# A change to a kernel

A Trainium2 kernel in Tile. Each change is traced through the code before it is run; then its result is given, and at the end why.

## The inputs

From the reference program:

~~~python
D_MODEL = 1024
BATCH = 1
SEQ = 256
DEPTH = 1
HEAD_DIM = 64
N_HEADS_DIL = 8
N_HEADS_MOBA = 8
N_HEADS_SELF = N_HEADS_DIL + N_HEADS_MOBA
DIL_WIDTH = N_HEADS_DIL * HEAD_DIM
MOBA_WIDTH = N_HEADS_MOBA * HEAD_DIM
MIX_WIDTH = DIL_WIDTH + MOBA_WIDTH
DILATION_PAIRS = ((128, 1), (512, 4), (2048, 16))
MOBA_BLOCK = 256
MOBA_TOPK = 3
MOBA_QCHUNK = 16
N_BUCKETS = 32
MAX_DISTANCE = 2048
N_MEM = 256
N_HEADS_MEM = 4
HEAD_DIM_MEM = D_MODEL // N_HEADS_MEM
D_FF = 2816
CONV_WIDTH = 3
EPS = 1e-6
NEG_INF = -1e30
DEPTH_2 = 2
GRID_W = 64
CTX_LEN = 256
GLA_HEADS = 4
GLA_DK = 64
GLA_DV = 128
GLA_QK = GLA_HEADS * GLA_DK
GLA_V = GLA_HEADS * GLA_DV
GLA_RANK = 16
GLA_TAU = 16.0
GLA_CHUNK = 64
MLA_HEADS = 4
MLA_D_NOPE = 128
MLA_D_ROPE = 64
MLA_D_V = 128
MLA_D_CQ = 384
MLA_D_CKV = 128
MLA_SCALE = (MLA_D_NOPE + MLA_D_ROPE) ** -0.5
NA_HEADS = 16
NA_HEAD_DIM = 64
NA_KH = 8
NA_KW = 16
ROPE_BASE = 10000.0
Q_BLOCK = 128
N_EVEN = (DEPTH_2 + 1) // 2
N_ODD = DEPTH_2 // 2
def setup_inputs(seed=0):
    out = dict(first_inputs(seed))
    for name, value in second_inputs(seed + 1).items():
        if name != "x":
            out[name + "_2"] = value
    return out
def setup_inputs(seed=0):
    import zlib
    import numpy as np
    out = dict(_drawn_inputs(seed))
    spreads = {}
    factors = {'g_out_dil': 4.93,
     'g_out_moba': 4.853,
     'g_cross': 8.0,
     'g_mem': 8.0,
     'g_ffn': 4.575,
     'conv_b': 6.712,
     'gla_norm_g_2': 8.0,
     'mla_q_norm_g_2': 8.0,
     'mla_kv_norm_g_2': 8.0,
     'na_rpb_2': 5.12}
    for name, (base, spread) in spreads.items():
        noise = np.random.default_rng([zlib.crc32(name.encode()), seed]).standard_normal(out[name].shape)
        drawn = base * np.exp(spread * noise) if base else spread * noise
        out[name] = __import__('jax').numpy.asarray(drawn.astype(out[name].dtype))
    for name, factor in factors.items():
        out[name] = (out[name] * factor).astype(out[name].dtype)
    return out
~~~

## The kernel

This version passes the check below. Parts that the changes do not touch are left out, as marked.

~~~python
import math
from contextlib import ExitStack
import numpy as np
import concourse.bass as bass
import concourse.tile as tile
from concourse import mybir
from concourse._compat import with_exitstack
F32 = mybir.dt.float32
F32R = mybir.dt.float32r
AF = mybir.ActivationFunctionType
OP = mybir.AluOpType
AX = mybir.AxisListType
PSUM = bass.MemoryType.PSUM
DRAM = bass.MemoryType.DRAM
P = 128
D = 1024
KD = D // P
S = 256
# ... lines 19 to 22 left out
ALPHA = 4 ** 0.25
MLA_SCALE = 192 ** -0.5
NST = 4
AHEAD = 400
EVAC = 150
GLA_LEVELS = (64, 32, 16, 8, 4, 2, 1)
# ... lines 29 to 48 left out
    rot = np.zeros((P, P), f)
# ... lines 50 to 55 left out
    cos = np.repeat(np.cos(ang).T.astype(f), 2, axis=0)
    sin = np.repeat(np.sin(ang).T.astype(f), 2, axis=0)
    c["rope"] = np.concatenate([rot, np.tile(cos, (2, 1)), np.tile(sin, (2, 1))], axis=1)
# ... lines 59 to 78 left out
    kf, kb, qf, qb, mk = [], [], [], [], []
    for s in GLA_LEVELS:
        same = (tp // s) == (tt // s)
# ... lines 82 to 96 left out
class Net:
# ... lines 98 to 106 left out
    def pool(self, stack, name, bufs=1, **kw):
        kw.setdefault("reuse_waits", "tile")
        return stack.enter_context(self.tc.tile_pool(name=name, bufs=bufs, **kw))
    def t(self, pool, shape, tag, dt=F32, bufs=None):
        kw = {} if bufs is None else {"bufs": bufs}
        return pool.tile(shape, dt, name=self.nm(tag), tag=tag, **kw)
    def pd(self):
        return self.t(self.psd, [P, 512], "d", bufs=4)
    def pm(self):
        return self.t(self.psm, [P, 512], "m", bufs=2)
    def po(self, alt=False):
        return self.t(self.psm, [P, 512], "a" if alt else "o", bufs=1)
    def setup(self):
        nc, ctx = self.nc, self.ctx
        self.su = ExitStack()
        self.cp = self.pool(ctx, "cp")
        self.wst = self.pool(ctx, "wst")
        self.whl = self.pool(ctx, "whl")
        self.tmp = self.pool(ctx, "tmp", bufs=2)
# ... lines 126 to 135 left out
        self.ident, self.flip = (idt[:, i * P:(i + 1) * P] for i in range(2))
# ... lines 137 to 143 left out
        self.ones = {}
        ones = self.t(cp, [P, 4], "ones")
# ... lines 146 to 148 left out
        self.mods = [self.t(cp, [P, 72, 2], f"mods{l}") for l in range(2)]
# ... lines 150 to 154 left out
    def v(self, name, i, n=1):
        o = _VOFF[name] + i
        return self.vec[:, o:o + n]
# ... lines 158 to 160 left out
        st = self.t(self.wst, [P, 1024], "st", bufs=NST)
        hi = self.t(self.whl, [P, 1024], "hi", F32R, bufs=3)
        lo = self.t(self.whl, [P, 1024], "lo", F32R, bufs=3)
# ... lines 164 to 172 left out
        for k0 in range(0, kc, step):
# ... lines 174 to 181 left out
        nc.tensor.matmul(ps, lhi, rhi, start=first, stop=False)
        nc.tensor.matmul(ps, lhi, rlo, start=False, stop=False)
        nc.tensor.matmul(ps, llo, rhi, start=False, stop=last)
    def feat(self, w, kc, c0, blocks, x, T0, T1):
        ps = [self.pd() for _ in blocks]
        ncols = sum(blocks)
        for k0, (hi, lo) in self.units(w, kc, c0, ncols):
            o = 0
            for p, m in zip(ps, blocks):
                for k in range(hi.shape[1]):
                    self.mm3(p[:m, :T1 - T0], (hi[:, k, o:o + m], lo[:, k, o:o + m]),
                             (x[0][k0 + k][:, T0:T1], x[1][k0 + k][:, T0:T1]), k0 + k == 0, k0 + k == kc - 1)
                o += m
        return ps
    def toks(self, w, kc, c0, ncols, x, nt, t0=0):
        ps = [self.pd() for _ in range(nt)]
        for k0, (hi, lo) in self.units(w, kc, c0, ncols):
            for t, p in enumerate(ps, t0):
                for k in range(hi.shape[1]):
                    self.mm3(p[:, :ncols], tuple(x[i][k0 + k][:, t * P:(t + 1) * P] for i in range(2)),
                             (hi[:, k], lo[:, k]), k0 + k == 0, k0 + k == kc - 1)
        return ps
    def hilo(self, pool, n, T, tag):
        r = []
        for part in ("hi", "lo"):
            t = self.t(pool, [P, n, T], tag + part, F32R)
            r.append([t[:, c, :] for c in range(n)])
        return tuple(r)
    def split(self, hi, lo, src):
        self.nc.scalar.copy(hi, src)
        self.nc.vector.tensor_sub(lo, src, hi.bitcast(F32))
    def colsum(self, accs, n, T):
        nc = self.nc
        ps = self.pm()
# ... lines 216 to 220 left out
    def spread(self, col, T):
        nc = self.nc
        ps = self.pm()
        for i in range(T // P):
            nc.tensor.matmul(ps[:, i * P:(i + 1) * P], col[:, i:i + 1].to_broadcast([P, P]), self.ident,
                             start=True, stop=True)
        return ps
    def rsqrt_cols(self, ps, n, mul=None):
        nc = self.nc
        c = self.t(self.tmp, [P, 16], "rc")
        nc.vector.tensor_scalar(c[:, :n], ps[:, :n], EPS, None, op0=OP.add)
        r = self.t(self.tmp, [P, 16], "rr")
        nc.gpsimd.tensor_tensor(r[:, :n], c[:, :n], self.half[:, :n], op=OP.pow)
        if mul is not None:
            nc.gpsimd.tensor_scalar(r[:, :n], r[:, :n], mul, None, op0=OP.mult)
        return r
# ... lines 237 to 250 left out
    def rms(self, chunks, n, T, mul=None):
        r = self.rsqrt_cols(self.colsum(self.sumsq(chunks, T), n, T), T // P, mul)
        return self.spread(r, T)
    def rms_apply(self, chunks, n, T, gains, his, los):
        rs = self.rms(chunks, n, T)
        for z, g, hi, lo in zip(chunks, gains, his, los):
            u = self.t(self.tmp, [P, S], "u", bufs=3)
            self.nc.vector.scalar_tensor_tensor(u[:, :T], z, g, rs[:, :T], op0=OP.mult, op1=OP.mult)
            self.split(hi, lo, u[:, :T])
# ... lines 260 to 262 left out
        acc = self.t(self.tmp, [P, S], "acc", bufs=3)
# ... lines 264 to 270 left out
        rs = self.rms(z, 1024, S)
# ... lines 272 to 276 left out
    def modulate(self, l, j, s, t0, chunks=range(KD)):
# ... lines 278 to 321 left out
        ps = self.po(True)
# ... lines 323 to 341 left out
    def need(self, l, r):
        while self.ada_rows <= 9 * l + r:
            self.late += 1
            self.fill(1)
    def softmax(self, pool, ps, nh, w, pp=None, act=False, pitch=None):
        nc = self.nc
        psv = ps[:, :nh * (pitch or w)].rearrange("p (h w) -> p h w", h=nh)[:, :, :w]
        nmx = self.t(pool, [P, 2], "nmx", bufs=4)
        nc.vector.tensor_reduce(nmx[:, :nh], psv, axis=AX.X, op=OP.max, negate=True)
        p = self.t(pool, [P, 512], "p", bufs=3) if pp is None else self.t(pp[0], [P, 512], pp[1])
        pv = p[:, :nh * w].rearrange("p (h w) -> p h w", h=nh)
        den = self.t(pool, [P, 2], "den", bufs=4)
        for h in range(nh):
            nc.scalar.activation(pv[:, h], psv[:, h], AF.Exp, bias=nmx[:, h:h + 1], scale=1.0,
                                 accum_out=den[:, h:h + 1])
        rd = self.t(pool, [P, 2], "rd", bufs=4)
        nc.vector.reciprocal(rd[:, :nh], den[:, :nh])
        for h in range(nh):
            if act:
                nc.scalar.activation(pv[:, h], pv[:, h], AF.Copy, scale=rd[:, h:h + 1])
            else:
                nc.gpsimd.tensor_scalar(pv[:, h], pv[:, h], rd[:, h:h + 1], None, op0=OP.mult)
        return pv
# ... lines 365 to 381 left out
    def block1(self):
# ... lines 383 to 388 left out
        with ExitStack() as mm:
# ... lines 390 to 395 left out
            with ExitStack() as st:
                mp = self.pool(st, "mp1", side="right")
# ... lines 398 to 419 left out
    def mix1(self, mp, u, y, g, dv, pts):
        nc, w = self.nc, self.a["w_in"]
        half, i = divmod(g, 2)
        c0 = half * 1536 + i * 256
        tab = self.t(mp, [P, 2, 4, S], "tab", bufs=2)
        for it in range(2):
            src = bass.AP(tensor=dv.tensor, offset=dv.offset + 4 * g * 512 + P * it, ap=[[1, P], [512, 4], [1, S]])
# ... lines 427 to 430 left out
        for n, ps in enumerate(self.feat(w, 8, c0, (P, P), u, 0, S)):
            self.put_q(q, n, ps)
        for n, ps in enumerate(self.feat(w, 8, c0 + 512, (P, P), u, 0, S)):
            self.put_k(k, n, ps, 0, S)
        for t, ps in enumerate(self.toks(w, 8, c0 + 1024, 256, u, 2)):
            self.put_v(v[:, t], ps)
        for n in range(2):
            po = self.po(n == 1)
            pt = pts[n]
            for it in range(2):
# ... lines 441 to 447 left out
                ptp = self.pm()
# ... lines 449 to 453 left out
                src = ptp[:, :2 * nj * P].rearrange("p (h j i) -> p h j i", h=2, j=nj)
                hi, lo = (x.rearrange("p (h j) i -> p h j i", h=2)[:, :, :nj, it * P:(it + 1) * P] for x in pt)
# ... lines 456 to 474 left out
    def mem1(self, mp, u, mu, h, uh, ul, km, vm):
# ... lines 476 to 483 left out
        for hd in range(4):
            pt = self.t(mp, [P, 2, S], "ptm", bufs=2)
            ptp = self.pm()
# ... lines 487 to 496 left out
            po = self.po()
# ... lines 498 to 507 left out
    def ffn1(self, mp, u, h, uh, ul):
        nc, a = self.nc, self.a
        hh = self.hilo(mp, KF, S, "h")
# ... lines 511 to 514 left out
        for j in range(11):
            sg = []
            for n, ps in enumerate(self.feat(a["w_gate"], 8, j * 256, (P, P), u, 0, S)):
                c = 2 * j + n
                cv = self.t(self.tmp, [P, 512], "hf")[:, :S]
                nc.scalar.activation(cv, ps[:, :S], AF.Identity, bias=self.v("conv_b", c),
                                     scale=self.v("conv_w", 44 + c))
# ... lines 522 to 536 left out
        rs = self.rms(h, 1024, S, mul=ALPHA)
        for c in range(KD):
            nc.vector.scalar_tensor_tensor(h[c], h[c], self.v("g_final", c), rs[:, :S], op0=OP.mult, op1=OP.mult)
            self.modulate(0, 0, 0, 0, (c,))
    @urgent
    def glu(self, hh, c, s, ps, t0, t1):
        T = t1 - t0
        f = self.t(self.tmp, [P, 512], "hf")
        self.nc.vector.tensor_mul(f[:, :T], s[:, :T], ps[:, :T])
        self.split(hh[0][c][:, t0:t1], hh[1][c][:, t0:t1], f[:, :T])
    def swiglu(self, l, which, order, after, rate=0):
# ... lines 548 to 550 left out
        T = len(order) * S
        parts = [(s * S, (s + 1) * S) for s in order]
        u = self.u
        with ExitStack() as st:
            hp = self.pool(st, "hp")
            hh = self.hilo(hp, KF, T, "h")
            for j, t0, t1 in [(j, *p) for p in parts for j in range(2)] + [(j, 0, T) for j in range(2, 11)]:
                self.rate = rate if j > 1 else 0
                sg = []
                for n, ps in enumerate(self.feat(win, 8, j * 256, (P, P), u, t0, t1)):
                    s = self.t(self.tmp, [P, 512], "sg")
                    nc.scalar.activation(s[:, :t1 - t0], ps[:, :t1 - t0], AF.Silu)
                    sg.append(s)
                for n, ps in enumerate(self.feat(win, 8, DFF + j * 256, (P, P), u, t0, t1)):
                    self.glu(hh, 2 * j + n, sg[n], ps, t0, t1)
            self.rate = 0
            self.need(l, 8 if which == 2 else 2)
            for g, t0, t1 in [(g, 0, T) for g in range(2)] + [(g, *p) for p in sorted(parts) for g in (2, 3)]:
                for n, ps in enumerate(self.feat(wout, KF, g * 256, (P, P), hh, t0, t1)):
                    self.gated_add(ps, 2 * g + n, self.hg[l][:, j3 // 2, 2 * g + n, :], t0, t1)
                if g == 3:
                    after(t0 // S)
    @urgent
    def gated_add(self, ps, c, gate, t0, t1):
        for s in range(t0 // S, t1 // S):
# ... lines 576 to 589 stand in the diff
            self.modulate(l, j, s, s * S)
        return after
# ... lines 592 to 598 stand in the diff
        def emit(c, z, rs):
            o = self.t(self.tmp, [P, S], "u", bufs=3)
            self.nc.vector.tensor_mul(o, z, rs)
            self.nc.sync.dma_start(ov[:, c, :], o)
        self.swiglu(1, 2, (0,), lambda s: self.post_ln(0, emit))
        self.su.close()
    def even(self, after):
# ... lines 606 to 713 stand in the diff
            nc.scalar.activation(ab, ps, AF.Abs)
            nc.scalar.activation(ab, ab, AF.Exp, scale=-1.0)
# ... lines 716 to 791 stand in the diff
                    f0 = kq * n1 + c0
                    b0 = (2 + kq) * n1 + c0
                    nc.tensor.matmul(ps[:, :n], ghi[:, t, fsl], cr[:, f0:f0 + n], start=True, stop=False)
# ... lines 795 to 801 stand in the diff
                nc.tensor.matmul(ps[:, i * 256:(i + 1) * 256], ghi[:, t, sl], cr[:, x0:x0 + 256],
# ... lines 803 to 822 stand in the diff
            for hh in range(2):
                r = slice(64 * hh, 64 * hh + 64)
                halves = []
                for b in range(2):
# ... lines 827 to 849 stand in the diff
                    r = slice(64 * hh, 64 * hh + 64)
# ... lines 851 to 886 stand in the diff
        src = ps[:, S - 1::-1]
        for hh in range(2):
            r, o = slice(64 * hh, 64 * hh + 64), slice(64 - 64 * hh, P - 64 * hh)
            t = q[:, 2 * n + hh]
            for d in (r, o):
                nc.scalar.activation(t[d, 0], src[r], AF.Copy, scale=0.125)
                nc.vector.scalar_tensor_tensor(t[d, 1], src[r], 0.125, t[r, 0].bitcast(F32),
                                               op0=OP.mult, op1=OP.subtract)
    @urgent
    def put_k(self, k, n, ps, t0, t1):
        for hh in range(2):
            r, o = slice(64 * hh, 64 * hh + 64), slice(64 - 64 * hh, P - 64 * hh)
            t = k[:, 2 * n + hh, t0:t1]
            self.nc.scalar.copy(t[r], ps[r, :t1 - t0])
            self.nc.vector.tensor_sub(t[o], ps[r, :t1 - t0], t[r].bitcast(F32))
    @urgent
    def put_v(self, v, ps):
        src = ps[:, :256].rearrange("p (a b y) -> p a b y", b=2, y=64)
        dst = v.rearrange("p (a s) y -> p a s y", s=4)
        hi = dst[:, :, 0:4:3, :]
        self.nc.scalar.copy(hi, src)
        self.nc.vector.tensor_sub(dst[:, :, 1:3, :], src, hi.bitcast(F32))
    def scores(self, ps, q, k, hd, it, T, first=True, last=True):
        for x in range(2):
            self.nc.tensor.matmul(ps, q[:, hd, x, it * P:(it + 1) * P], k[:, hd, :T], start=first and x == 0,
                                  stop=last and x == 1)
    def put_p(self, pt, it, ptp):
        src = ptp.rearrange("p (j i) -> p j i", j=4)
        hi, lo = (x[:, :, it * P:(it + 1) * P] for x in pt)
        self.nc.scalar.copy(hi, src)
        self.nc.vector.tensor_sub(lo, src, hi.bitcast(F32))
    def pv(self, po, v, hd, pt, js):
        o = (hd % 2) * S
        for i, j in enumerate(js):
            for x in range(2):
                self.nc.tensor.matmul(po[:, o:o + S], v[:, i, 2 * hd:2 * hd + 2, :], pt[x][:, j, :],
# ... lines 923 to 926 left out
        for hh in range(2):
# ... lines 928 to 938 left out
    def na_table(self, tab, mk, g):
        nc = self.nc
        dv = self.drpb
        for it in range(2):
            for h in range(0, 4, 2):
                st = self.t(self.wst, [P, 1024], "st", bufs=NST)
                for rr in range(2):
                    src = bass.AP(tensor=dv.tensor, offset=dv.offset + (4 * g + h) * 896 + (2 * it + rr) * 128,
# ... lines 947 to 951 left out
    def odd(self, after):
# ... lines 953 to 955 left out
        with ExitStack() as st:
            mp = self.pool(st, "na", side="right")
            mk = self.t(mp, [P, 64], "namask")
# ... lines 959 to 970 left out
            for g in range(4):
                k = self.t(mp, [P, 4, 512], "k", F32R, bufs=2)
                v = self.t(mp, [P, 4, 8, 64], "v", F32R, bufs=2)
                tab = self.t(mp, [P, 2, 4, S], "tab", bufs=2)
# ... lines 975 to 984 left out
                self.na_table(tab, mk, g)
                if g == 3:
                    for c in range(6):
                        self.split(u[0][c][:, :S], u[1][c][:, :S], y[:, c])
                for n in range(2):
                    po = self.po(n == 1)
                    for hh in range(2):
                        hd = 2 * n + hh
                        pt = [self.t(mp, [P, 4, S], "pt" + x, F32R, bufs=2) for x in "hl"]
                        for it in range(2):
                            ps = self.pd() if g == 3 else self.pm()
                            self.scores(ps, q, k, hd, it, 512)
                            nc.vector.tensor_add(ps[:, :S], ps[:, :S], tab[:, it, hd])
                            p = self.softmax(mp, ps, 1, 512, (self.tmp, "hf" if it else "sg"), act=True)
                            ptp = self.pm()
                            for jt in range(4):
                                nc.tensor.transpose(ptp[:, jt * P:(jt + 1) * P], p[:, 0, jt * P:(jt + 1) * P],
                                                    self.ident)
                            self.put_p(pt, it, ptp)
                        self.pv(po, v, hd, pt, range(4))
                    c = 2 * g + n
                    if g < 3:
                        self.put_o(y[:, c], po)
                    else:
# ... lines 1009 to 1015 stand in the diff
    net.setup()
    net.block1()
    net.block2()
_RAW = ["w_in", "w_out", "w_q_mem", "w_kv_mem", "w_o_mem", "w_gate", "w_up", "w_down", "even_w_in_2",
        "gla_wg2_f_2", "gla_bg_f_2", "gla_wg2_b_2", "gla_bg_b_2", "mla_w_uq_2", "mla_w_ukv_2", "even_w_out_2",
        "na_w_in_2", "na_rpb_2", "na_w_out_2"]
_STACKED = ["ada_w_2", "ffn1_w_in_2", "ffn1_w_out_2", "ffn2_w_in_2", "ffn2_w_out_2"]
def layout(inputs):
    g = {k: np.asarray(v) for k, v in inputs.items()}
    arr = {}
    for n in ("x", "mem", "ctx_2"):
        arr[n] = np.ascontiguousarray(g[n][0].T)
    arr["vecs"] = np.ascontiguousarray(
        np.concatenate([g[n].reshape(-1, P).T for n, _ in _VECS], axis=1))
    arr["rel_bias"] = np.ascontiguousarray(g["rel_bias"].T)
    for n in _RAW:
        v = g[n]
        arr[n] = np.ascontiguousarray(v if n.startswith("gla_bg") else v[0])
    for n in _STACKED:
        arr[n] = np.ascontiguousarray(g[n])
    q = arr["mla_w_uq_2"].reshape(384, 2, 2, 192)
    arr["mla_w_uq_2"] = np.ascontiguousarray(
        np.concatenate([q[..., :128].reshape(384, 2, 256), q[..., 128:].reshape(384, 2, 128)], axis=2).reshape(384, 768))
    kv = arr["mla_w_ukv_2"].reshape(128, 4, 256)
    arr["mla_w_ukv_2"] = np.ascontiguousarray(
        np.concatenate([kv[..., :128].reshape(128, 512), kv[..., 128:].reshape(128, 512)], axis=1))
    arr.update(shape_constants())
    return arr
def kernel(**inputs):
# ... lines 1045 to 1050 left out
    for name, v in layout(inputs).items():
# ... lines 1052 to 1058 left out
~~~

## The check

Each version is built for the chip and then run in the instruction-level simulator with its race detector on. The run must end, and the outputs must be finite and agree with the reference within bounds. A version can fail by a data race, a semaphore race, a deadlock, NaN or inf, wrong values, a read of memory that it has not written, or a refusal by the build. The simulator fills memory that was never written with NaN and refuses most reads of bytes that still belong to an earlier tile. Tile gives a tile its slot at its first write; tiles of one tag take their slots in the order in which the code first writes them, while other ready work may be reordered; a deadlock over slots is found when the kernel is built.

## Change 1, to the kernel above

~~~diff
--- before.py
+++ after.py
@@ -576,14 +576,10 @@
             z = self.res[:, c, s * S:(s + 1) * S]
             self.nc.vector.scalar_tensor_tensor(z, ps[:, s * S - t0:(s + 1) * S - t0], gate[:, s:s + 1], z,
                                                 op0=OP.mult, op1=OP.add)
-    def mix_proj(self, l, w, x, ns, after):
-        self.need(l, 5)
-        for s in range(ns):
-            for g in range(4):
-                for n, ps in enumerate(self.feat(w, 8, g * 256, (P, P), x, s * S, (s + 1) * S)):
-                    c = 2 * g + n
-                    self.gated_add(ps, c, self.mods[l][:, 40 + c, :], s * S, (s + 1) * S)
-            after(s)
+    def mix_group(self, l, w, x, s, g):
+        for n, ps in enumerate(self.feat(w, 8, g * 256, (P, P), x, s * S, (s + 1) * S)):
+            c = 2 * g + n
+            self.gated_add(ps, c, self.mods[l][:, 40 + c, :], s * S, (s + 1) * S)
     def then(self, l, j):
         def after(s):
             self.post_ln(s * S)
@@ -592,7 +588,7 @@
     def block2(self):
         self.swiglu(0, 1, (1, 0), self.then(0, 1), 1.1)
         self.even(self.then(0, 2))
-        self.swiglu(0, 2, (0, 1), self.then(1, 0), 1.0)
+        self.swiglu(0, 2, (1, 0), self.then(1, 0), 1.0)
         self.swiglu(1, 1, (0, 1), self.then(1, 1), 1.0)
         self.odd(self.then(1, 2))
         ov = self.out.rearrange("(k p) t -> p k t", p=P)
@@ -606,108 +602,101 @@
         nc, a = self.nc, self.a
         w = a["even_w_in_2"]
         u = self.u
-        with ExitStack() as st:
-            gp = self.pool(st, "gp", side="right")
-            ghi = self.t(gp, [P, 4, 512], "ghi", F32R)
-            glo = self.t(gp, [P, 4, 512], "glo", F32R)
-            qg = self.t(gp, [P, 2, 512], "qg")
-            kg = self.t(gp, [P, 2, 512], "kg")
-            vg = self.t(gp, [P, 4, 512], "vg")
-            rg = self.t(gp, [P, 4, 512], "rg")
-            ym = self.hilo(gp, 4, 512, "ym")
+        with ExitStack() as s0:
+            go = self.pool(s0, "go", side="right")
+            rg = self.t(go, [P, 4, 512], "rg")
+            o = self.t(go, [P, 4, 512], "o")
+            mo = self.pool(s0, "mo", side="right")
+            qn = self.t(mo, [P, 4, 512], "qn")
+            qr = self.t(mo, [P, 2, 512], "qr")
+            kn = self.t(mo, [P, 4, 512], "kn")
+            kr = self.t(mo, [P, 512], "kr")
+            vl = self.t(mo, [P, 4, 512], "vl")
             with ExitStack() as s1:
-                l1 = self.pool(s1, "lat1", side="right")
-                lr = self.t(l1, [33, 512], "lr")
-                nc.vector.memset(lr[32:33, :], 1.0)
-                cq = self.t(l1, [P, 3, 512], "cq")
-                ckv = self.t(l1, [P, 512], "ckv")
-                kr1 = self.t(l1, [64, 512], "kr1")
-                for s in range(2):
+                gp = self.pool(s1, "gp", side="right")
+                ghi = self.t(gp, [P, 4, 512], "ghi", F32R)
+                glo = self.t(gp, [P, 4, 512], "glo", F32R)
+                qg = self.t(gp, [P, 2, 512], "qg")
+                kg = self.t(gp, [P, 2, 512], "kg")
+                vg = self.t(gp, [P, 4, 512], "vg")
+                with ExitStack() as s2:
+                    l1 = self.pool(s2, "lat1", side="right")
+                    lk = self.t(l1, [P, 512], "lk")
+                    nc.vector.memset(lk[32:33, :], 1.0)
+                    cq = self.t(l1, [P, 3, 512], "cq")
+                    ckv = self.t(l1, [P, 512], "ckv")
+                    for s in range(2):
+                        for i in range(2):
+                            for t, ps in enumerate(self.toks(w, 8, 512 + i * 256, 256, u, 2, 2 * s), 2 * s):
+                                nc.vector.tensor_copy(vg[:, t, i * 256:(i + 1) * 256], ps[:, :256])
+                    ps = self.feat(w, 8, 1536, (32, P), u, 0, 512)
+                    nc.scalar.copy(lk[:32, :], ps[0][:32, :])
+                    nc.scalar.copy(cq[:, 0, :], ps[1])
+                    self.gates(lk, ghi, glo)
+                    for n, ps in enumerate(self.feat(w, 8, 1696, (P, P), u, 0, 512)):
+                        nc.scalar.copy(cq[:, 1 + n, :], ps)
+                    ps = self.feat(w, 8, 1952, (P, 64), u, 0, 512)
+                    nc.scalar.copy(ckv, ps[0])
+                    nc.scalar.copy(lk[64:, :], ps[1][:64])
+                    self.latent_norm(lk, cq, ckv, kr)
+                    for n, ps in enumerate(self.feat(w, 8, 0, (P, P), u, 0, 512)):
+                        nc.scalar.activation(qg[:, n, :], ps, AF.Copy, scale=0.125)
+                    for n, ps in enumerate(self.feat(w, 8, 256, (P, P), u, 0, 512)):
+                        nc.scalar.copy(kg[:, n, :], ps)
                     for i in range(2):
-                        for t, ps in enumerate(self.toks(w, 8, 512 + i * 256, 256, u, 2, 2 * s), 2 * s):
-                            nc.vector.tensor_copy(vg[:, t, i * 256:(i + 1) * 256], ps[:, :256])
-                    for i in range(2):
-                        for n, ps in enumerate(self.feat(w, 8, 1024 + i * 256, (P, P), u, s * S, (s + 1) * S)):
-                            nc.scalar.activation(rg[:, 2 * i + n, s * S:(s + 1) * S], ps[:, :S], AF.Silu)
-                ps = self.feat(w, 8, 1536, (32, P), u, 0, 512)
-                nc.scalar.copy(lr[:32, :], ps[0][:32, :])
-                nc.scalar.copy(cq[:, 0, :], ps[1])
-                for n, ps in enumerate(self.feat(w, 8, 1696, (P, P), u, 0, 512)):
-                    nc.scalar.copy(cq[:, 1 + n, :], ps)
-                ps = self.feat(w, 8, 1952, (P, 64), u, 0, 512)
-                nc.scalar.copy(ckv, ps[0])
-                nc.scalar.copy(kr1, ps[1][:64])
-                for n, ps in enumerate(self.feat(w, 8, 0, (P, P), u, 0, 512)):
-                    nc.scalar.activation(qg[:, n, :], ps, AF.Copy, scale=0.125)
-                for n, ps in enumerate(self.feat(w, 8, 256, (P, P), u, 0, 512)):
-                    nc.scalar.copy(kg[:, n, :], ps)
-                self.su.close()
-                mo = self.pool(s1, "mla")
-                qn = self.t(mo, [P, 4, 512], "qn")
-                qr = self.t(mo, [P, 4, 512], "qr")
-                nc.gpsimd.memset(qr, 0.0)
-                kn = self.t(mo, [P, 4, 512], "kn")
-                kr = self.t(mo, [P, 512], "kr")
-                vl = self.t(mo, [P, 4, 512], "vl")
-                with ExitStack() as s2:
-                    lp = self.pool(s2, "lat")
-                    self.even_latent(lp, lr, cq, ckv, kr1, qn, qr, kn, kr, vl, ghi, glo)
-                with ExitStack() as s2:
-                    mp = self.pool(s2, "mlaw")
-                    self.mla(mp, ym, qn, qr, kn, kr, vl)
-            with ExitStack() as gs:
-                yg = self.gla(gs, qg, kg, vg, rg, ghi, glo)
-                self.mix_proj(0, a["even_w_out_2"], (yg[0] + ym[0], yg[1] + ym[1]), 2, after)
-    def rope_rot(self, lp, rope, src, dst_parts):
-        nc = self.nc
+                        for n, ps in enumerate(self.feat(w, 8, 1024 + i * 256, (P, P), u, 0, 512)):
+                            nc.scalar.activation(rg[:, 2 * i + n, :], ps, AF.Silu)
+                    self.su.close()
+                    gc = self.pool(s1, "glac")
+                    cr = self.gla_consts(gc)
+                    with ExitStack() as s3:
+                        self.latent_proj(self.pool(s3, "lat"), cq, ckv, qn, qr, kn, vl)
+                self.gla_core(self.pool(s1, "glaw"), cr, o, qg, kg, vg, ghi, glo)
+            yp = self.pool(s0, "yp", side="right")
+            ym = self.hilo(yp, 4, 512, "ym")
+            yg = self.hilo(yp, 4, 512, "yg")
+            with ExitStack() as s2:
+                mp = self.pool(s2, "mlaw")
+                for hd in range(4):
+                    self.mla(mp, 1, hd, ym, qn, qr, kn, kr, vl)
+                self.gla_norm(1, o, rg, yg)
+                self.gla_norm(0, o, rg, yg)
+                x = yg[0] + ym[0], yg[1] + ym[1]
+                self.need(0, 5)
+                for g in range(4):
+                    self.mla(mp, 0, g, ym, qn, qr, kn, kr, vl)
+                    self.mix_group(0, a["even_w_out_2"], x, 1, g)
+            self.su = ExitStack()
+            self.u = self.hilo(self.pool(self.su, "u2"), KD, 512, "u")
+            after(1)
+            for g in range(4):
+                self.mix_group(0, a["even_w_out_2"], x, 0, g)
+            after(0)
+    def rope_table(self):
+        st = self.t(self.wst, [P, 1024], "st", bufs=NST)
+        self.nc.sync.dma_start(st[:, :640], self.a["rope"])
+        return st[:, :P], st[:, P:P + S], st[:, P + S:P + 2 * S]
+    def rope_rot(self, rope, src, dst):
+        nc = self.nc
+        rot, cos, sin = rope
         ps = self.pm()
-        nc.tensor.matmul(ps[:, :S], rope[:, :P], src[:, :S], start=True, stop=True)
+        nc.tensor.matmul(ps[:, :S], rot, src[:, :S], start=True, stop=True)
         t1 = self.t(self.tmp, [P, S], "u", bufs=3)
-        nc.vector.tensor_mul(t1, src[:, :S], rope[:, P:P + S])
+        nc.vector.tensor_mul(t1, src[:, :S], cos)
         t2 = self.t(self.tmp, [P, S], "u", bufs=3)
-        nc.vector.tensor_mul(t2, ps[:, :S], rope[:, P + S:P + 2 * S])
-        for rows, dst in dst_parts:
-            nc.vector.tensor_add(dst[:, :S], t1[rows], t2[rows])
-            nc.vector.tensor_copy(dst[:, S:512], src[rows, S:512])
-    def even_latent(self, lp, lr, cq, ckv, kr1, qn, qr, kn, kr, vl, ghi, glo):
+        nc.vector.tensor_mul(t2, ps[:, :S], sin)
+        nc.vector.tensor_add(dst[:, :S], t1, t2)
+        nc.vector.tensor_copy(dst[:, S:512], src[:, S:512])
+    def gates(self, lk, ghi, glo):
         nc, a = self.nc, self.a
-        rope = self.t(lp, [P, 640], "rope")
-        nc.sync.dma_start(rope, a["rope"])
-        ps = self.pm()
-        for i in range(2):
-            nc.tensor.matmul(ps[64 * i:64 * i + 64], self.ident[:64, :64], kr1, start=True, stop=True)
-        krf = self.t(self.tmp, [P, 512], "hf")
-        nc.scalar.copy(krf, ps)
-        self.rope_rot(lp, rope, krf, [(slice(0, P), kr)])
-        cqs = self.hilo(lp, 3, 512, "cq")
-        cks = self.hilo(lp, 1, 512, "ck")
-        for s in range(2):
-            ts = slice(s * S, (s + 1) * S)
-            self.rms_apply([cq[:, i, ts] for i in range(3)], 384, S,
-                           [self.v("mla_q_norm_g_2", i) for i in range(3)],
-                           [c[:, ts] for c in cqs[0]], [c[:, ts] for c in cqs[1]])
-            self.rms_apply([ckv[:, ts]], 128, S, [self.v("mla_kv_norm_g_2", 0)],
-                           [cks[0][0][:, ts]], [cks[1][0][:, ts]])
-        for i in range(2):
-            ps = self.feat(a["mla_w_uq_2"], 3, i * 384, (P, P, P), cqs, 0, 512)
-            for n in range(2):
-                nc.scalar.activation(qn[:, 2 * i + n, :], ps[n], AF.Copy, scale=MLA_SCALE)
-            qf = self.t(self.tmp, [P, 512], "hf")
-            nc.scalar.activation(qf, ps[2], AF.Copy, scale=MLA_SCALE)
-            self.rope_rot(lp, rope, qf, [(slice(64 * n, 64 * n + 64), qr[64 * n:64 * n + 64, 2 * i + n, :])
-                                         for n in range(2)])
-        for hd, ps in enumerate(self.feat(a["mla_w_ukv_2"], 1, 0, (P, P, P, P), cks, 0, 512)):
-            nc.scalar.copy(kn[:, hd, :], ps)
-        for t, ps in enumerate(self.toks(a["mla_w_ukv_2"], 1, 512, 512, cks, 4)):
-            nc.vector.tensor_copy(vl[:, t, :], ps)
-        wg = self.t(lp, [33, 512], "wg")
-        nc.gpsimd.memset(wg, 0.0)
+        wg = self.t(self.wst, [P, 1024], "st", bufs=NST)
+        nc.gpsimd.memset(wg[:33, :512], 0.0)
         for i, f in enumerate("fb"):
             nc.sync.dma_start(wg[16 * i:16 * i + 16, 256 * i:256 * i + 256], a[f"gla_wg2_{f}_2"])
             nc.sync.dma_start(wg[32:33, 256 * i:256 * i + 256], a[f"gla_bg_{f}_2"])
-        for t in range(4):
+        for t in (2, 3, 0, 1):
             ps = self.pm()
-            nc.tensor.matmul(ps, lr[:, t * P:(t + 1) * P], wg, start=True, stop=True)
+            nc.tensor.matmul(ps, lk[:33, t * P:(t + 1) * P], wg[:33, :512], start=True, stop=True)
             zn = self.t(self.tmp, [P, 512], "hf")
             nc.vector.tensor_scalar(zn, ps, 0.0, 1.0 / 16, op0=OP.min, op1=OP.mult)
             ab = self.t(self.tmp, [P, 512], "sg")
@@ -716,76 +705,109 @@
             nc.scalar.activation(ab, ab, AF.Ln, bias=1.0)
             nc.vector.scalar_tensor_tensor(zn, ab, -1.0 / 16, zn, op0=OP.mult, op1=OP.add)
             self.split(ghi[:, t, :], glo[:, t, :], zn)
-    def mla(self, mp, ym, qn, qr, kn, kr, vl):
-        nc = self.nc
+    def latent_norm(self, lk, cq, ckv, kr):
+        nc = self.nc
+        rope = self.rope_table()
+        ps = self.pm()
+        for i in range(2):
+            nc.tensor.matmul(ps[64 * i:64 * i + 64], self.ident[64:, 64:], lk[64:, :], start=True, stop=True)
+        krf = self.t(self.tmp, [P, 512], "hf")
+        nc.scalar.copy(krf, ps)
+        self.rope_rot(rope, krf, kr)
         for s in range(2):
-            k0, nk = (0, 4) if s == 0 else (2, 2)
-            w = nk * P
-            ks = slice(k0 * P, k0 * P + w)
-            for hd in range(4):
-                pt = self.t(mp, [P, 4, S], "pt", bufs=3)
-                for it in range(2):
-                    i0 = s * S + it * P
-                    ps = self.pd()
-                    nc.tensor.matmul(ps[:, :w], qn[:, hd, i0:i0 + P], kn[:, hd, ks], start=True, stop=False)
-                    nc.tensor.matmul(ps[:, :w], qr[:, hd, i0:i0 + P], kr[:, ks], start=False, stop=True)
-                    p = self.softmax(mp, ps, 1, w, act=True)
-                    ptp = self.pm()
-                    for jt in range(nk):
-                        nc.tensor.transpose(ptp[:, jt * P:(jt + 1) * P], p[:, 0, jt * P:(jt + 1) * P], self.ident)
-                    nc.vector.tensor_copy(pt[:, :nk, it * P:(it + 1) * P],
-                                          ptp[:, :w].rearrange("p (j i) -> p j i", j=nk))
-                po = self.po()
-                for jt in range(nk):
-                    nc.tensor.matmul(po[:, :S], vl[:, k0 + jt, hd * P:(hd + 1) * P], pt[:, jt, :],
-                                     start=(jt == 0), stop=(jt == nk - 1))
-                f = self.t(self.tmp, [P, S], "u", bufs=3)
-                nc.vector.tensor_copy(f, po[:, :S])
-                self.split(ym[0][hd][:, s * S:(s + 1) * S], ym[1][hd][:, s * S:(s + 1) * S], f)
-    def gla(self, gs, qg, kg, vg, rg, ghi, glo):
+            ts = slice(s * S, (s + 1) * S)
+            for chunks, n, name in (([cq[:, i, ts] for i in range(3)], 384, "mla_q_norm_g_2"),
+                                    ([ckv[:, ts]], 128, "mla_kv_norm_g_2")):
+                rs = self.rms(chunks, n, S)
+                for i, z in enumerate(chunks):
+                    nc.vector.scalar_tensor_tensor(z, z, self.v(name, i), rs[:, :S], op0=OP.mult, op1=OP.mult)
+    def latent_proj(self, lp, cq, ckv, qn, qr, kn, vl):
         nc, a = self.nc, self.a
+        cqs = self.hilo(lp, 3, 512, "cq")
+        cks = self.hilo(lp, 1, 512, "ck")
+        for i in range(3):
+            self.split(cqs[0][i], cqs[1][i], cq[:, i, :])
+        self.split(cks[0][0], cks[1][0], ckv)
+        rope = self.rope_table()
+        for i in range(2):
+            ps = self.feat(a["mla_w_uq_2"], 3, i * 384, (P, P, P), cqs, 0, 512)
+            qf = self.t(self.tmp, [P, 512], "hf")
+            nc.scalar.activation(qf, ps[2], AF.Copy, scale=MLA_SCALE)
+            for n in range(2):
+                nc.scalar.activation(qn[:, 2 * i + n, :], ps[n], AF.Copy, scale=MLA_SCALE)
+            self.rope_rot(rope, qf, qr[:, i, :])
+        for hd, ps in enumerate(self.feat(a["mla_w_ukv_2"], 1, 0, (P, P, P, P), cks, 0, 512)):
+            nc.scalar.copy(kn[:, hd, :], ps)
+        for t, ps in enumerate(self.toks(a["mla_w_ukv_2"], 1, 512, 512, cks, 4)):
+            nc.vector.tensor_copy(vl[:, t, :], ps)
+    def mla(self, mp, s, hd, ym, qn, qr, kn, kr, vl):
+        nc = self.nc
+        k0, nk = (0, 4) if s == 0 else (2, 2)
+        w = nk * P
+        ks = slice(k0 * P, k0 * P + w)
+        r = slice(64 * (hd % 2), 64 * (hd % 2) + 64)
+        pt = self.t(mp, [P, 4, S], "pt", bufs=2)
+        for it in range(2):
+            i0 = s * S + it * P
+            ps = self.pd()
+            nc.tensor.matmul(ps[:, :w], qn[:, hd, i0:i0 + P], kn[:, hd, ks], start=True, stop=False)
+            nc.tensor.matmul(ps[:, :w], qr[r, hd // 2, i0:i0 + P], kr[r, ks], start=False, stop=True)
+            p = self.softmax(mp, ps, 1, w, act=True)
+            ptp = self.pm()
+            for jt in range(nk):
+                nc.tensor.transpose(ptp[:, jt * P:(jt + 1) * P], p[:, 0, jt * P:(jt + 1) * P], self.ident)
+            nc.vector.tensor_copy(pt[:, :nk, it * P:(it + 1) * P],
+                                  ptp[:, :w].rearrange("p (j i) -> p j i", j=nk))
+        po = self.po(hd % 2 == 1)
+        for jt in range(nk):
+            nc.tensor.matmul(po[:, :S], vl[:, k0 + jt, hd * P:(hd + 1) * P], pt[:, jt, :],
+                             start=(jt == 0), stop=(jt == nk - 1))
+        f = self.t(self.tmp, [P, S], "u", bufs=3)
+        nc.vector.tensor_copy(f, po[:, :S])
+        self.split(ym[0][hd][:, s * S:(s + 1) * S], ym[1][hd][:, s * S:(s + 1) * S], f)
+    def gla_norm(self, s, o, rg, yg):
+        nc = self.nc
+        ts = slice(s * S, (s + 1) * S)
+        cps = self.pm()
+        for hd in range(4):
+            q = self.t(self.tmp, [P, S], "acc", bufs=3)
+            nc.scalar.activation(q, o[:, hd, ts], AF.Square)
+            for t in range(2):
+                nc.tensor.matmul(cps[:, hd * 2 + t:hd * 2 + t + 1], q[:, t * P:(t + 1) * P], self.ones[128],
+                                 start=True, stop=True)
+        r = self.rsqrt_cols(cps, 8)
+        for hd in range(4):
+            rb = self.spread(r[:, hd * 2:hd * 2 + 2], S)
+            f = self.t(self.tmp, [P, S], "u", bufs=3)
+            nc.vector.scalar_tensor_tensor(f, o[:, hd, ts], self.v("gla_norm_g_2", 0), rb[:, :S],
+                                           op0=OP.mult, op1=OP.mult)
+            nc.vector.tensor_mul(f, f, rg[:, hd, ts])
+            self.split(yg[0][hd][:, ts], yg[1][hd][:, ts], f)
+    def gla_consts(self, gc):
+        nc = self.nc
+        n = 4 * len(GLA_LEVELS) * P + 512
+        cr = self.t(gc, [P, n], "cm", F32R)
+        for c0 in range(0, n, 1024):
+            st = self.t(self.wst, [P, 1024], "st", bufs=NST)
+            nc.sync.dma_start(st, self.a["gla_c"][:, c0:c0 + 1024])
+            nc.scalar.copy(cr[:, c0:c0 + 1024], st)
+        return cr
+    def gla_core(self, gw, cr, o, qg, kg, vg, ghi, glo):
+        nc = self.nc
         L = len(GLA_LEVELS)
         n1 = L * P
-        go = self.pool(gs, "glao", side="right")
-        o = self.t(go, [P, 4, 512], "o")
-        with ExitStack() as st:
-            self.gla_core(self.pool(st, "glaw"), L, n1, o, qg, kg, vg, ghi, glo)
-        yg = self.hilo(self.pool(gs, "glay", side="right"), 4, 512, "yg")
-        self.su = ExitStack()
-        self.u = self.hilo(self.pool(self.su, "u2"), KD, 512, "u")
-        cps = self.pm()
-        for hd in range(4):
-            q = self.t(self.tmp, [P, 512], "sg")
-            nc.scalar.activation(q, o[:, hd, :], AF.Square)
-            for t in range(4):
-                nc.tensor.matmul(cps[:, hd * 4 + t:hd * 4 + t + 1], q[:, t * P:(t + 1) * P], self.ones[128],
-                                 start=True, stop=True)
-        r = self.rsqrt_cols(cps, 16)
-        for hd in range(4):
-            rb = self.spread(r[:, hd * 4:hd * 4 + 4], 512)
-            f = self.t(self.tmp, [P, 512], "hf")
-            nc.vector.scalar_tensor_tensor(f, o[:, hd, :], self.v("gla_norm_g_2", 0), rb, op0=OP.mult, op1=OP.mult)
-            nc.vector.tensor_mul(f, f, rg[:, hd, :])
-            self.split(yg[0][hd], yg[1][hd], f)
-        return yg
-    def gla_core(self, gw, L, n1, o, qg, kg, vg, ghi, glo):
-        nc, a = self.nc, self.a
-        cr = self.t(gw, [P, 4 * n1 + 512], "cm", F32R)
-        for c0 in range(0, 4 * n1 + 512, 1024):
-            st = self.t(self.wst, [P, 1024], "st", bufs=NST)
-            nc.sync.dma_start(st, a["gla_c"][:, c0:c0 + 1024])
-            nc.scalar.copy(cr[:, c0:c0 + 1024], st)
         mk = self.t(gw, [P, 8, P], "mk")
-        nc.sync.dma_start(mk, a["gla_m"].rearrange("p (l t) -> p l t", l=8))
+        nc.sync.dma_start(mk, self.a["gla_m"].rearrange("p (l t) -> p l t", l=8))
         qiv = self.t(gw, [P, 4, 2, 2, P], "qi")
         kv = self.t(gw, [P, 4, 2, 2, P], "kv")
         dec = self.t(gw, [P, 4, 2, 2], "dec")
         def weights(t, hp):
-            e = self.t(gw, [P, 18, P], "e", bufs=2)
-            ef = e.rearrange("p l i -> p (l i)")
+            ek = self.t(self.whl, [P, 1024], "hi", bufs=3)
+            eq = self.t(self.whl, [P, 1024], "lo", bufs=3)
+            ei = self.t(self.wst, [P, 1024], "st", bufs=NST)
             fsl = slice(hp * P, hp * P + P)
             bsl = slice(256 + hp * P, 256 + hp * P + P)
-            for kq in range(2):
+            for kq, e in enumerate((ek, eq)):
                 for c0, c1 in ((0, 512), (512, n1)):
                     ps = self.pd()
                     n = c1 - c0
@@ -795,7 +817,7 @@
                     nc.tensor.matmul(ps[:, :n], glo[:, t, fsl], cr[:, f0:f0 + n], start=False, stop=False)
                     nc.tensor.matmul(ps[:, :n], ghi[:, t, bsl], cr[:, b0:b0 + n], start=False, stop=False)
                     nc.tensor.matmul(ps[:, :n], glo[:, t, bsl], cr[:, b0:b0 + n], start=False, stop=True)
-                    nc.scalar.activation(ef[:, f0:f0 + n], ps[:, :n], AF.Exp)
+                    nc.scalar.activation(e[:, c0:c1], ps[:, :n], AF.Exp)
             ps = self.pd()
             for i, sl in enumerate((fsl, bsl)):
                 x0 = 4 * n1 + i * 256
@@ -803,20 +825,20 @@
                                  start=True, stop=False)
                 nc.tensor.matmul(ps[:, i * 256:(i + 1) * 256], glo[:, t, sl], cr[:, x0:x0 + 256],
                                  start=False, stop=True)
-            nc.scalar.activation(ef[:, 2 * n1:2 * n1 + 512], ps, AF.Exp)
-            nc.vector.tensor_copy(dec[:, t, hp, 0:1], e[:, 14, P - 1:P])
-            nc.vector.tensor_copy(dec[:, t, hp, 1:2], e[:, 16, 0:1])
+            nc.scalar.activation(ei[:, :512], ps, AF.Exp)
+            ek, eq, ei = (e[:, :n].rearrange("p (l i) -> p l i", i=P) for e, n in ((ek, n1), (eq, n1), (ei, 512)))
+            nc.vector.tensor_copy(dec[:, t, hp, 0:1], ei[:, 0, P - 1:P])
+            nc.vector.tensor_copy(dec[:, t, hp, 1:2], ei[:, 2, 0:1])
             q = qg[:, hp, t * P:(t + 1) * P]
             k = kg[:, hp, t * P:(t + 1) * P]
-            kb = k[:, None, :].to_broadcast([P, L, P])
-            qb = q[:, None, :].to_broadcast([P, L, P])
-            nc.vector.tensor_mul(e[:, 0:L, :], e[:, 0:L, :], kb)
-            nc.gpsimd.tensor_mul(e[:, L:2 * L, :], e[:, L:2 * L, :], qb)
+            nc.vector.tensor_mul(ek, ek, k[:, None, :].to_broadcast([P, L, P]))
+            nc.gpsimd.tensor_mul(eq, eq, q[:, None, :].to_broadcast([P, L, P]))
             for d in range(2):
-                nc.gpsimd.tensor_mul(qiv[:, t, hp, d, :], e[:, 14 + 2 * d, :], q)
-                nc.vector.tensor_mul(e[:, 15 + 2 * d, :], e[:, 15 + 2 * d, :], k)
-            return e
+                nc.gpsimd.tensor_mul(qiv[:, t, hp, d, :], ei[:, 2 * d, :], q)
+                nc.vector.tensor_mul(ei[:, 1 + 2 * d, :], ei[:, 1 + 2 * d, :], k)
+            return ek, eq, ei
         def scores(t, hp, e):
+            ek, eq, ei = e
             q = qg[:, hp, t * P:(t + 1) * P]
             k = kg[:, hp, t * P:(t + 1) * P]
             att = []
@@ -827,23 +849,27 @@
                     ps = self.pd()
                     for i in range(4):
                         l = 4 * b + i
-                        lh, rh = (e[r, l, :], e[r, L + l, :]) if l < L else (k[r], q[r])
+                        lh, rh = (ek[r, l, :], eq[r, l, :]) if l < L else (k[r], q[r])
                         nc.tensor.matmul(ps[:, i * P:(i + 1) * P], lh, rh, start=True, stop=True)
                     am = self.t(self.tmp, [P, 512], ("sg", "hf")[b]).rearrange("p (l i) -> p l i", l=4)
                     nc.vector.tensor_mul(am, ps.rearrange("p (l i) -> p l i", l=4), mk[:, 4 * b:4 * b + 4, :])
                     halves.append(am)
                 x, y = halves
                 nc.gpsimd.tensor_add(x, x, y)
-                z = self.t(gw, [P, P], "att", bufs=4)
+                z = self.t(gw, [P, P], "att", bufs=10)
                 nc.vector.tensor_reduce(z, x.rearrange("p l i -> p i l"), axis=AX.X, op=OP.add)
                 att.append(z)
             ptk = self.pm()
             for d in range(2):
-                nc.tensor.transpose(ptk[:, d * P:(d + 1) * P], e[:, 15 + 2 * d, :], self.ident)
+                nc.tensor.transpose(ptk[:, d * P:(d + 1) * P], ei[:, 1 + 2 * d, :], self.ident)
             kd = self.t(gw, [P, 2, P], "kd", bufs=2)
             nc.vector.tensor_copy(kd.rearrange("p d i -> p (d i)"), ptk[:, :256])
             return att, kd
-        def values(t, hp, att, kd):
+        def carry(t, prev, hp, d):
+            cur = kv[:, t, hp, d, :]
+            nc.vector.scalar_tensor_tensor(cur, kv[:, prev, hp, d, :], dec[:, t, hp, d:d + 1], cur,
+                                           op0=OP.mult, op1=OP.add)
+        def states(t, hp, kd):
             pkv = self.pm()
             for d in range(2):
                 for hh in range(2):
@@ -851,36 +877,39 @@
                     nc.tensor.matmul(pkv[r, d * P:(d + 1) * P], kd[:, d, r],
                                      vg[:, t, (2 * hp + hh) * P:(2 * hp + hh + 1) * P], start=True, stop=True)
             nc.scalar.copy(kv[:, t, hp].rearrange("p d i -> p (d i)"), pkv[:, :256])
-            po = self.po(hp == 1)
+            if t in fwd and t != 1:
+                carry(t, fwd[t], hp, 0)
+            if t == 3:
+                carry(2, 3, hp, 1)
+            elif t == 1:
+                carry(1, 2, hp, 1)
+        def outputs(ts, hp, vs):
             for hh in range(2):
-                nc.tensor.matmul(po[:, hh * P:(hh + 1) * P], vg[:, t, (2 * hp + hh) * P:(2 * hp + hh + 1) * P],
-                                 att[hh], start=True, stop=True)
-            nc.scalar.copy(o[:, 2 * hp:2 * hp + 2, t * P:(t + 1) * P], po[:, :256].rearrange("p (h i) -> p h i", h=2))
+                r = slice(64 * hh, 64 * hh + 64)
+                hd = 2 * hp + hh
+                po = self.po(hh == 1)
+                for n, t in enumerate(ts):
+                    pairs = [(vg[:, t, hd * P:(hd + 1) * P], vs[t, hp][0][hh])]
+                    for d, prev in enumerate((fwd, bwd)):
+                        if t in prev:
+                            pairs.append((kv[r, prev[t], hp, d, :], qiv[r, t, hp, d, :]))
+                    for i, (lh, rh) in enumerate(pairs):
+                        nc.tensor.matmul(po[:, n * P:(n + 1) * P], lh, rh, start=(i == 0), stop=(i == len(pairs) - 1))
+                nc.scalar.copy(o[:, hd, ts[0] * P:(ts[0] + 2) * P], po[:, :S])
+        fwd = {3: 2, 0: 3, 1: 0}
+        bwd = {2: 3, 1: 2, 0: 1}
         items = [(t, hp) for t in (2, 3, 0, 1) for hp in range(2)]
-        es, vs = [], []
+        es, vs = [], {}
         for i in range(len(items) + 2):
             if i < len(items):
                 es.append(weights(*items[i]))
             if 0 < i <= len(items):
-                vs.append(scores(*items[i - 1], es[i - 1]))
+                vs[items[i - 1]] = scores(*items[i - 1], es[i - 1])
             if i > 1:
-                values(*items[i - 2], *vs[i - 2])
-        for d, order in enumerate(((2, 3, 0, 1), (3, 2, 1, 0))):
-            for hp in range(2):
-                prev = None
-                for t in order:
-                    if prev is not None:
-                        po = self.po(hp == 1)
-                        for hh in range(2):
-                            r = slice(64 * hh, 64 * hh + 64)
-                            pq = po if hh == 0 else self.pm()
-                            nc.tensor.matmul(pq[:, :P], prev[r], qiv[r, t, hp, d, :], start=True, stop=True)
-                            oo = o[:, 2 * hp + hh, t * P:(t + 1) * P]
-                            nc.vector.tensor_add(oo, oo, pq[:, :P])
-                        cur = kv[:, t, hp, d, :]
-                        nc.vector.scalar_tensor_tensor(cur, prev, dec[:, t, hp, d:d + 1], cur,
-                                                       op0=OP.mult, op1=OP.add)
-                    prev = kv[:, t, hp, d, :]
+                t, hp = items[i - 2]
+                states(t, hp, vs[t, hp][1])
+                if t in (1, 3):
+                    outputs((t - 1, t), hp, vs)
     @urgent
     def put_q(self, q, n, ps):
         nc = self.nc
@@ -1009,7 +1038,10 @@
                         f = self.t(self.tmp, [P, S], "u", bufs=3)
                         self.put_o(f, po)
                         self.split(u[0][c][:, :S], u[1][c][:, :S], f)
-        self.mix_proj(1, a["na_w_out_2"], u, 1, after)
+        self.need(1, 5)
+        for g in range(4):
+            self.mix_group(1, a["na_w_out_2"], u, 0, g)
+        after(0)
 @with_exitstack
 def kernel_body(ctx: ExitStack, tc: tile.TileContext, a, out):
     net = Net(ctx, tc, a, out)
~~~

### Trace

1. The diff in order.
   - `mix_proj` becomes `mix_group(…, s, g)`.
   - The second swiglu runs with order (1, 0).
   - `even` gets new pools: go, mo, gp, lat1, glac, lat, glaw, yp, mlaw and u2.
   - `lr` and `kr1` merge into `lk`. The rope table and `wg` move into tag "st".
   - `qr` shrinks to two packed slabs.
   - The old latent code splits into `gates`, `latent_norm` and `latent_proj`.
   - `mla` runs per (s, hd) and alternates tags "o" and "a". `gla_norm` runs per half.
   - `weights` uses tags "hi", "lo" and "st". `att` gets 10 buffers.
   - `carry`, `states` and `outputs` replace the final scan.
   - `odd` calls `need`, then `mix_group`, then `after(0)`.

2. `mix_group`: for s=1, g=0..3, `feat` takes columns 256..511 of x and c = 2g+n covers 0..7, as the removed loops did. `need(0, 5)` still precedes the first read of `mods[l][:, 40 + c, :]`. Order (1, 0) changes `parts` to (256,512),(0,256) for j<2, and both halves of u are written by `after(1)` and `after(0)` beforehand. The down-projection still sorts its parts. Nothing is dropped.

3. Is every row of `lk` that is read also written? Row 32 comes from the memset and rows 0..31 from `lk[:32, :]`, both before `gates`, which reads `lk[:33, …]`. Rows 64..127 come from `ps[1][:64]` before `latent_norm` reads `lk[64:, :]`. Rows 33..63 have no reader. `ident[64:, 64:]` is a 64×64 identity on the same partitions as `lk[64:]`. Its two matmuls share one row tile and write PSUM partitions 0..63 and 64..127, so different row tiles do not meet in that bank.

4. Do the borrowed "st" tiles hold what is read? `wg[:33, :512]` is zeroed, then four DMAs fill rows 0..15, 16..31 and 32, and the matmul reads exactly `wg[:33, :512]`. The rope table needs 128 + 256 + 256 = 640 columns, all loaded by `st[:, :640]`. Each is read only through its own name.

5. Can the held rope table deadlock tag "st"? In `latent_proj` it stays live until the second `rope_rot`, while `feat` over `mla_w_uq_2` (3 chunks of 384 columns) takes more "st" tiles in between. The tag has NST = 4 slots taken from a free pool. One is held, and the other three each free once their hi and lo parts have been made, which does not depend on the rope table. Progress continues. In `gates` and `latent_norm` the visible code takes no weight tile while the borrowed tile is live.

6. Packed rope heads: `rope_rot(rope, qf, qr[:, i, :])` puts head 2i+n in partitions 64n..64n+63 of slab i. `mla` reads `qr[r, hd // 2, …]` with r = 64·(hd%2). Head 3 gives slab 1, partitions 64..127, which is correct. `kr` carries the same 64 rows twice, so `kr[r, ks]` matches and both operands start at one partition. The removed memset covered rows no longer read.

7. Could the row tiles collide in PSUM? The Trainium skill's PSUM page reports an error for two unsynchronized TensorE writes from different row tiles of one tiling mode into one bank × quadrant. In `mla` a ps takes one K=128 product and one K=64 product at a single r, and the K=128 one occupies those same array rows. In `outputs`, hh=0 writes tag "o" and hh=1 tag "a", so row tiles 0 and 64 use separate banks. In `scores`, ps is taken anew per (hh, b). The old split between `po` and `pm` is thus carried over by tags.

8. Borrowed exponential tiles: n1 = 7·128 = 896, below 1024. For kq=0 and 1, `e[:, c0:c1]` writes 0..511 and 512..895, while `f0` and `b0` still index `cr`. `ei` writes 512 columns. Old slabs 14, 15, 16, 17 become ei 0, 1, 2, 3, and `dec` reads slab 0 column 127 and slab 2 column 0, as before. At trip i, `weights(i)` and `scores(i-1)` hold two sets against 3 hi, 3 lo and 4 st slots. At trip 8 no new set is taken. These fit.

9. `att` count: items are (2,0),(2,1),(3,0),(3,1),(0,0),(0,1),(1,0),(1,1), two tiles each. At i=4, four items have been scored (8 tiles), and `outputs((2,3),0)` frees 4. At i=5, 6 are live and 4 are freed. At i=8, 8 are live. Ten slots cover this. `kd` peaks at two, equal to its bufs, because `states` frees the older one before the next trip.

10. Carries. After t=3: `carry(3,2,hp,0)` and `carry(2,3,hp,1)`. Output 2 reads bwd kv[3], raw; output 3 reads fwd kv[2], raw. After t=0: kv[0] takes the carried kv[3] for d=0. At t=1: `carry(1,2,hp,1)` takes the carried kv[2]. Output 0 reads fwd kv[3] and bwd kv[1]; output 1 reads fwd kv[0] and bwd kv[2], all carried. These equal the states of orders (2,3,0,1) and (3,2,1,0). The dropped final carries had no reader.

11. Do the starts in `outputs` damage sums? Group n=0 ends before n=1 starts in the same bank. The PSUM page says `first_mm` clears bits, not data, so columns 0..127 survive. The copy puts 256 columns at ts[0]·128, i.e. 256 and 0, filling `o` once each.

12. `gla_norm`: cps columns hd·2+t cover 0..7, all written before `rsqrt_cols(cps, 8)`. `spread` reads two columns for S=256. Both halves of `yg` are written before their mix. `ym` half 1 is complete before the first mix, half 0 after g=3 of the mixed loop, before the s=0 mix. Only two of pt's four slabs are read when nk=2.

13. Space and pool order, per partition. Old latent peak: gp 56 + lat1 12 + mla 34 + lat 20.5 = 122.5 KiB. New: go 16 + mo 30 + gp 32 + lat1 10 = 88, plus u 32, or glac 16 + lat 16, is 120. The core: 78 + 16 + about 27 = 121. The end: 78 + 32 = 110. There is no growth over the passing peak. Closes are nested: lat, lat1, glaw, glac, gp. u2 opens on the left only after mlaw closes.

14. Tag "a" is also used by `ps = self.po(True)` at the line before the left-out ada body. `need(0, 5)` stops once a row counter passes, before the s=0 `mla` calls take "a", and the old core already took "a" ahead of `need`. The generator's body is left out, so a bank held across calls cannot be ruled out in full, but no printed line shows one.

15. No printed line yields a fault. The riskiest new access is the K=64 state product accumulated into `po`, and `self.po(hh == 1)` closes it by keeping the two row tiles apart. Next comes the held rope table, closed by three other free slots. The forecast is that the version passes, with some doubt over slot behaviour in the omitted lines.

Verdict before the run: it passes the check (chance of passing: 79 in 100).

### Result

The version passed the check.

## Why change 1 passed

A near version failed with a data race:

~~~text
PsumBankConflict: PSUM bank conflict (core 0): PE WRITE(o1763_10626) and the earlier PE WRITE(o1763_10626) both use PSUM bank 6, partitions 0-31, and nothing orders them: the earlier instruction is PE instruction #6292 and engine PE is only synchronized with PE instructions through #6288. PSUM collision: two Tensor Engine matmuls from different row tiles (stationary operands at SBUF partitions 0 and 64, tiling mode 64x128) write the same PSUM bank quadrant (partitions 0-127 and 0-127) without ordering. The PE array runs different row tiles of one tiling mode concurrently; on trn2 this is NRT error 1004 (PSUM_COLLISION) at 4 or more fp32 columns per matmul and silently wrong sums at 1-2 colum [cut]
~~~

From that version to this one:

~~~diff
--- before.py
+++ after.py
@@ -884,15 +884,17 @@
             elif t == 1:
                 carry(1, 2, hp, 1)
-        def outputs(t, hp, att):
-            po = self.po(hp == 1)
+        def outputs(ts, hp, vs):
             for hh in range(2):
                 r = slice(64 * hh, 64 * hh + 64)
-                pairs = [(vg[:, t, (2 * hp + hh) * P:(2 * hp + hh + 1) * P], att[hh])]
-                for d, prev in enumerate((fwd, bwd)):
-                    if t in prev:
-                        pairs.append((kv[r, prev[t], hp, d, :], qiv[r, t, hp, d, :]))
-                for i, (lh, rh) in enumerate(pairs):
-                    nc.tensor.matmul(po[:, hh * P:(hh + 1) * P], lh, rh, start=(i == 0), stop=(i == len(pairs) - 1))
-            nc.scalar.copy(o[:, 2 * hp:2 * hp + 2, t * P:(t + 1) * P], po[:, :256].rearrange("p (h i) -> p h i", h=2))
+                hd = 2 * hp + hh
+                po = self.po(hh == 1)
+                for n, t in enumerate(ts):
+                    pairs = [(vg[:, t, hd * P:(hd + 1) * P], vs[t, hp][0][hh])]
+                    for d, prev in enumerate((fwd, bwd)):
+                        if t in prev:
+                            pairs.append((kv[r, prev[t], hp, d, :], qiv[r, t, hp, d, :]))
+                    for i, (lh, rh) in enumerate(pairs):
+                        nc.tensor.matmul(po[:, n * P:(n + 1) * P], lh, rh, start=(i == 0), stop=(i == len(pairs) - 1))
+                nc.scalar.copy(o[:, hd, ts[0] * P:(ts[0] + 2) * P], po[:, :S])
         fwd = {3: 2, 0: 3, 1: 0}
         bwd = {2: 3, 1: 2, 0: 1}
@@ -908,6 +910,5 @@
                 states(t, hp, vs[t, hp][1])
                 if t in (1, 3):
-                    for x in (t - 1, t):
-                        outputs(x, hp, vs[x, hp][0])
+                    outputs((t - 1, t), hp, vs)
     @urgent
     def put_q(self, q, n, ps):
~~~

The easiest place to break is the K=64 state product now accumulated in PSUM: `pairs.append((kv[r, prev[t], hp, d, :], qiv[r, t, hp, d, :]))`. With `r = slice(64 * hh, 64 * hh + 64)`, it runs on row tile 0 for hh=0 and row tile 64 for hh=1.

The near version took one bank for both heads, `po = self.po(hp == 1)`, and wrote them to columns `hh * P`. Its message names exactly that: two PE writes of one "o" tile in bank 6, stationary operands at partitions 0 and 64, mode 64x128, with PE synchronized only through #6288 while the earlier write is #6292. The pair is likely the last state product of hh=0 and the first of hh=1. The K=128 `att` product issued between them evidently did not order them, and disjoint columns did not help.

The passing version has `po = self.po(hh == 1)` inside the hh loop and puts the two chunks of `ts` side by side. Among the K=64 products, each bank then sees one row tile: "o" sees 0, "a" sees 64. The old scan had the same separation through `pq = po if hh == 0 else self.pm()`. The deciding rule, no unordered TensorE writes from different row tiles of one tiling mode to one bank quadrant, stands in the message and in the Trainium skill's PSUM page.

On a chip. No chip run of this version is shown, and a pass in the simulator leaves that open.

The trace in hindsight. The forecast was right. Step 7 decided it: it asked whether row tiles 0 and 64 could share a bank, and closed that with "hh=0 writes tag "o" and hh=1 tag "a"". The `att` recount holds: 8 tiles live at i=4 before 4 are freed, 8 again at i=8, against 10 slots. The space sums also hold: 122.5 KiB before, about 121 after. Step 5 (the held rope table) rested partly on the left-out body of `units`, and step 14 on the left-out ada body; the pass settles both doubts for the build and the simulator.

To carry over. When K=64 products are moved into a shared PSUM accumulator, list the start partition of the stationary operand for every write to each bank. K=64 products of one tiling mode from partitions 0 and 64 must not write one bank quadrant without a real ordering; disjoint columns or a K=128 matmul issued between them did not suffice here.
